# A change to a kernel

A Trainium2 kernel in raw Bass. Each change is traced through the code before it is run; then its result is given, and at the end why.

## The inputs

From the reference program:

~~~python
D_MODEL = 1024
BATCH = 1
SEQ = 512
DEPTH = 2
GRID_W = 64
CTX_LEN = 256
N_MIXERS = 2
N_MLA = (DEPTH + 1) // 2
N_HYENA = DEPTH // 2
MLA_HEADS = 16
QK_NOPE = 64
QK_ROPE = 32
QK_DIM = QK_NOPE + QK_ROPE
V_HEAD = 64
Q_LORA = 512
KV_LORA = 256
ROPE_THETA = 10000.0
Q_BLOCK = 128
HY_BANDS = 16
HY_POS_DIM = 1 + 2 * HY_BANDS
HY_FILTER_HIDDEN = 64
HY_DECAY_SLOW = math.log(100.0) / 1.5
HY_DECAY_FAST = math.log(100.0) / 0.3
HY_FILTER_INIT = 0.02
D_FF = 2816
EPS = 1e-6
F32 = jnp.float32
DEPTH_2 = 1
SSM_WIDTH = D_MODEL // 2
SSM_GROUP_SIZE = 16
SSM_GROUPS = SSM_WIDTH // SSM_GROUP_SIZE
SSM_STATE = 64
DT_MIN = 1e-3
DT_MAX = 1e-1
POOL_WIDTH = D_MODEL // 2
POOL_WINDOWS = (2, 4, 8, 16)
POOL_GROUPS = len(POOL_WINDOWS)
POOL_GROUP = POOL_WIDTH // POOL_GROUPS
N_IN = 2 * SSM_WIDTH + 2 * POOL_WIDTH + 2 * D_MODEL
_drawn_inputs = setup_inputs
def setup_inputs(seed=0):
    out = dict(first_inputs(seed))
    for name, value in second_inputs(seed + 1).items():
        if name != "x":
            out[name + "_2"] = value
    return out
def setup_inputs(seed=0):
    import zlib
    import numpy as np
    out = dict(_drawn_inputs(seed))
    spreads = {}
    factors = {'mla_g_q': 8.0,
     'hy_b_out': 8.0,
     'ffn_conv_b': 2.734,
     'b_in_2': 7.982,
     'ssm_log_dt_2': 45.384,
     'ssm_lam_re_2': 64.0,
     'ssm_lam_im_2': 38.432,
     'ssm_b_re_2': 54.736,
     'ssm_b_im_2': 58.968,
     'ssm_c_re_2': 56.36,
     'ssm_c_im_2': 55.88,
     'ssm_b_glu_2': 54.767}
    for name, (base, spread) in spreads.items():
        noise = np.random.default_rng([zlib.crc32(name.encode()), seed]).standard_normal(out[name].shape)
        drawn = base * np.exp(spread * noise) if base else spread * noise
        out[name] = jnp.asarray(drawn.astype(out[name].dtype))
    for name, factor in factors.items():
        out[name] = (out[name] * factor).astype(out[name].dtype)
    return out
~~~

## The kernel

This version passes the check below. Parts that the changes do not touch are left out, as marked.

~~~python
import math
from contextlib import ExitStack, contextmanager
import numpy as np
import concourse.bass as bass
from concourse import mybir
F32 = mybir.dt.float32
F32R = mybir.dt.float32r
ALU = mybir.AluOpType
ACT = mybir.ActivationFunctionType
AX = mybir.AxisListType
ds = bass.ds
P = 128
D = 1024
L = 512
LC = 256
LK = L + LC
KD = D // P
HEADS = 16
NOPE, ROPE, VH = 64, 32, 64
QL, KVL = 512, 256
DFF = 2816
KF = DFF // P
NUP = 2 * KF
# ... lines 24 to 41 left out
STAGES = [("dq", 4, 8), ("kv", 3, 8), ("head0", 1, 10), ("uv", 2, 8), ("heads", 7, 10), ("wo", 8, 8), ("up0", 44, 8),
# ... lines 43 to 46 left out
HEADS_AT = lambda p: FIRST_TILE["heads"] + p - 1 if p else FIRST_TILE["head0"]
# ... lines 48 to 91 left out
def build(nc, a):
    with ExitStack() as ctx:
# ... lines 94 to 107 left out
        HL = place("HL", [P, KD, L], F32R)
# ... lines 109 to 113 left out
        SC = place("SC", [P, 128], F32)
# ... lines 115 to 117 left out
        RSUM = SC[:, 16:24]
# ... lines 119 to 122 left out
        SL = place("SL", [P, 4, NM], F32)
        PW = place("PW", [P, 2, 4, NM], F32)
        RS = place("RS", [P, 16], F32)
# ... lines 126 to 136 left out
        V = r.put("V", [P, 6, HEADS * VH])
        p_at = r.at
        PR = [r.put(f"PR{i}", [P, 4, LK]) for i in range(2)]
# ... lines 140 to 150 left out
        CQS = [Region(ck_at + 4 * L * i).put(f"CQS{i}", [P, L]) for i in range(4)]
# ... lines 152 to 157 left out
        KPL = [r.put(f"KPL{i}", [P, LK], F32R) for i in range(2)]
# ... lines 159 to 171 left out
        SSQA = r.put("SSQA", [P, LK])
# ... lines 173 to 246 left out
        DROW = r.put("DROW", [1, D])
        assert r.at <= base + 4 * 3 * KD * L
        r = Region(hidl_at + 4 * KF * L)
        WN = [r.put(f"WN{i}", [P, 512]) for i in range(2)]
# ... lines 251 to 255 left out
        UA = r.put("UA", [P, 4, L])
        ZAB = r.put("ZAB", [P, 8, L])
# ... lines 258 to 262 left out
        GAB = r.put("GAB", [P, 16, L])
        PAD = 16
        ub_at = r.at
        UB = r.put("UB", [P, 4, PAD + L])
# ... lines 267 to 290 left out
        HB = SC[:, 104:120]
# ... lines 292 to 300 left out
        PS = ctx.enter_context(nc.psum_tensor("PS", [P, 8, 512], F32))
        def bank(n, w=512):
            return PS[:, n, 0:w]
# ... lines 304 to 309 left out
        tile_hi = sem("tile_hi")
        tile_split = sem("tile_split")
        tile_done = sem("tile_done")
        names = """par_in x_in0 x_in1 ctx_in c_in pack_in fpack_in mk_in0 mk_in1 mk_in2 mk_in3 mod_in0 mod_in1 tab_in
            consts silu_c mod_used mk mk_ev mk_t xadd uvp modx ab stat sqrt nt nh nl xsq fmm fa fsin
            cq_sq sq_add radd latent ckv_ev krot v_ev proj qready kready s_ready smax sexp s_tr pt pv ohi
            olo rcp pnorm resid rsq hin g_in hev hz vp tapmm window pq pqh pql he hs hs_out tv uth utl dft_o hcopy zd inv iev
# ... lines 317 to 319 left out
            half hstat hroot hroot2 hinv hsq2 hdiag hbc hnt hnh hnl rsq2 radd2 xdiag xbc oready dchain achain pchain out_done""".split()
        S = {n: sem("s_" + n) for n in names}
        FROM_ONE = "pt s_tr pv hid ml".split()
        NORMS = ["x0", "ctx", "cq", "ckx", "ckc"]
        NTILES = dict(x0=8, ctx=8, cq=4, ckx=2, ckc=2)
        NINDEX = {n: k for k, n in enumerate(NORMS)}
        NBASE, _n = {}, 0
        for n in NORMS:
            NBASE[n] = _n
            _n += NTILES[n]
        STAT_BANK = dict(x0=4, ctx=6, cq=7, ck=7)
        ROOTS = dict(x0=0, ctx=1, cq=2, ck=3)
        ROOT_AT = dict(x0=slice(0, 4), ctx=slice(4, 6), cq=slice(8, 12), ck=slice(0, 6))
        DIAGONALS = dict(x0=4, ctx=6, cq=10, ck=16)
        FIRST_DIAGONALS, FIRST_SPREADS = 16, 4
        GAIN = dict(x0=lambda k: (AB[:, 0, k:k + 1], AB[:, 1, k:k + 1]),
                    ctx=lambda k: (AB[:, 2, k:k + 1], AB[:, 3, k:k + 1]),
                    cq=lambda k: (par("gq", k), None), ckx=lambda k: (par("gkv", k), None),
# ... lines 338 to 342 left out
            return PS[:, 2 + k % 2, 0:256]
        def running_squares(stage):
            return SSQ[:, :] if stage == "down0" else bank(2)
        TMP_BANKS = dict(x0=(4, 4), ctx=(4, 5), cq=(2, 3), ckx=(2, 3), ckc=(2, 3))
# ... lines 347 to 353 stand in the diff
            return wide(0 if p else 6, LK)
        def half_gain(name, k):
            if name == "n2":
                return GG[:, k:k + 1], None
            return AB[:, 0, k:k + 1], AB[:, 1, k:k + 1]
        OUTS = dict(dq=4, kv=6, uv=12, wo=8, up0=44, down0=8, hyin=24, hyout=8, up1=44, down1=8,
# ... lines 360 to 364 left out
        RBASE = {stage: 10 * n for stage, n in HALVES.values()}
# ... lines 366 to 415 left out
        def pool_hyena(pool, split):
            for j in range(4):
                split("hyin", j)
            with pool.Fori(0, 12) as i:
                for j in range(2):
                    split("hyin", 4 + j, i, 2)
            with pool.Fori(0, 4) as i:
                for j in range(2):
                    split("hyout", j, i, 2)
        def pe_down0(pe, linear, mm3, chunk):
# ... lines 426 to 436 left out
            def filters(i):
# ... lines 438 to 442 left out
                elif i == 2:
# ... lines 444 to 467 left out
        def act_down0(act, squares, load_table):
            def window(n):
                if n >= 2:
                    act.wait_ge(S["pq"], 2 * n - 2)
                act.activation(WN[n % 2][:, :], ADEC[:, 512 * (n // 4):512 * (n // 4) + 512], ACT.Exp,
                               scale=par("tcol", n % 4)).then_inc(S["window"], 1)
            def taps_hi(n):
                if n >= 2:
                    act.wait_ge(tile_done, FILTER_AT[n // 2 - 1] + 1)
                for q, h in enumerate((PH, QH)):
                    act.wait_ge(S["pq"], 2 * n + q + 1)
                    act.copy(h[:, n % 2, :], bank(6 + q)).then_inc(S["pqh"], 1)
            def even_times(c):
                act.wait_ge(tile_done, FILTER_AT[2 * c] + 1)
                for part in range(4):
                    act.copy(HE[:, part, :], bank(2 + part)).then_inc(S["he"], 1)
# ... lines 484 to 489 left out
            act.copy(FW3N[0:HID_F, :], FW3[0:HID_F, :]).then_inc(S["achain"], 1)
            act.activation(FW3N[HID_F:P, :], FW3[HID_F:P, :], ACT.Identity, scale=-1.0).then_inc(S["achain"], 1)
# ... lines 492 to 522 left out
        def dve_down0(dve, link, residual, add_squares, columns):
            def taps(n):
# ... lines 525 to 527 left out
                ins = dve.tensor_tensor(bank(6), bank(6), WN[n % 2][:, :], ALU.mult)
                if k == 0:
                    link(ins)
                    ins = dve.tensor_tensor(PS[0:1, 6, :], PS[0:1, 6, :], DROW[0:1, 512 * c:512 * c + 512], ALU.add)
                ins.then_inc(S["pq"], 1)
# ... lines 533 to 580 left out
        def pe_hyena(pe, linear, first_halves, last_halves, mm3, chunk):
# ... lines 582 to 608 left out
            def back(n):
# ... lines 610 to 613 left out
                elif n >= 4:
                    pe.wait_ge(S["iev"], n - 3)
                for odd in range(2):
                    for m in range(4):
                        f, wave = m // 2, m % 2
                        ins = pe.matmul(PS[:, BACK_BANK[n % 4], 256 * odd:256 * odd + 256],
                                        HS[:, 2 * c + f, 2 * odd + wave, ct * P:(ct + 1) * P],
                                        G[:, 2 * f + wave, 256 * odd:256 * odd + 256], start=m == 0, stop=m == 3)
                ins.then_inc(S["inv"], 1)
# ... lines 623 to 668 left out
        BACK_BANK = (0, 1, 6, 7)
# ... lines 670 to 672 left out
        def act_hyena(act, norm_tail, squares, squares_half, load_table):
            def taken(n):
# ... lines 675 to 681 left out
                for edge, lo, hi in ((0, 1, L - 1), (1, 0, 1), (2, L - 1, L)):
                    ins = act.activation(z[:, lo:hi], src[:, lo:hi], ACT.Identity, scale=par("hcw", 24 + col),
                                         bias=HBC[:, edge, col:col + 1])
                ins.then_inc(S["hev"], 1)
            def values_hi(n):
# ... lines 687 to 689 left out
                act.copy(UTH[:, n % 4, :], bank(6 + n % 2)).then_inc(S["uth"], 1)
            def odd_spectrum(i):
                act.wait_ge(S["dft_o"], i + 1)
                for b, to in ((4, AO), (5, BO)):
                    act.copy(to[:, :], bank(b)).then_inc(S["hcopy"], 1)
            def y_hi(n):
                act.wait_ge(S["iev"], n + 1)
                act.copy(HH[:, n, :], X1[:, n, :]).then_inc(S["yhi"], 1)
# ... lines 698 to 720 left out
            for n in range(19, 23):
                taken(n)
                for k in (2 * (n - 19), 2 * (n - 19) + 1):
                    act.activation(X[:, k, :], X[:, k, :], ACT.Identity, bias=GG[:, k:k + 1], scale=1.0)
# ... lines 725 to 1031 left out
        def clear(act, block):
            act.activation(block, IDENT[:, 0:1].to_broadcast([P, block.shape[1]]), ACT.Identity, scale=0.0
                           ).then_inc(S["zero"], 1)
        def act_drives(act, n):
            if n < 4:
                clear(act, BBD[:, n // 2, 2 * (n % 2):2 * (n % 2) + 2, :, :].rearrange("p s m c -> p (s m c)"))
            if n in (6, 7):
# ... lines 1039 to 1041 left out
                for g in range(2):
                    r = row_half(g)
                    act.copy(BBD[r, part, 0, :, GC * g:GC * g + GC], BC[r, part, :, :]).then_inc(S["bb0"], 1)
# ... lines 1045 to 1047 left out
            if n in (12, 13):
                for k in range(4):
# ... lines 1050 to 1053 left out
                    act.copy(STG[k][:, :], bank(2 + k)).then_inc(S["bt_ev"], 1)
                    act.wait_ge(S["bt_ev"], c + 1)
                    act.dma_start(d_bt[:, c, :], STG[k][:, :]).then_inc(S["bt_out"], 16)
        def act_reads(act, n):
# ... lines 1058 to 1061 left out
            if n in (2, 3):
# ... lines 1063 to 1065 left out
                for g in range(2):
                    r = row_half(g)
                    act.activation(CBD[part][r, 0, :, GC * g:GC * g + GC], SCC[r, part, :, :], ACT.Identity,
                                   scale=-1.0 if part else 1.0).then_inc(S["cb0"], 1)
# ... lines 1070 to 1082 left out
        def waves(act, c):
# ... lines 1084 to 1090 left out
            act.activation(s[:, :], PHA[:, :], ACT.Sin, scale=math.pi).then_inc(S["wv"], 1)
            act.wait_ge(S["wv"], 4 * c + 2)
            act.activation(PHA[:, :], PHB[:, :], ACT.Sin, bias=SC[:, 6:7], scale=-math.pi).then_inc(S["wv"], 1)
            act.activation(co[:, :], PHB[:, :], ACT.Sin, bias=SC[:, 6:7], scale=-TWO_PI).then_inc(S["wv"], 1)
# ... lines 1095 to 1122 left out
        def sp_second(sp, ring):
# ... lines 1124 to 1139 left out
            for st, w in (("zab", "wzab"), ("ga", "wga")):
                with sp.Fori(0, 4) as i:
                    for j in range(2):
                        ring(st, a[w], j, i, 2)
# ... lines 1144 to 1152 left out
        def pool_second(pool, split):
            for st, n in (("in2a", 8), ("zab", 8), ("ga", 8), ("poolw", 1), ("glu", 4), ("gb", 8), ("branch", 8),
                          ("out2", 8)):
                for j in range(n):
                    split(st, j)
        def pe_second(pe, linear, first_halves, last_halves, mm3, chunk):
# ... lines 1159 to 1227 left out
                    pe.wait_ge(S["ybf"], j - 1)
                for k in range(4):
                    m = mm3(bank(GLU_BANK[j]), *chunk(place_of(t), k), YH[:, k, :], YL[:, k, :], k == 0, k == 3)
                m.then_inc(tile_done, 1)
            t = FIRST_TILE["gb"]
# ... lines 1233 to 1239 stand in the diff
            m.then_inc(tile_done, 1)
            for j in range(1, 8):
                fill("gb", j, 24 + j)
            def branches(j, i=0, per=0):
# ... lines 1244 to 1264 left out
        def act_second(act, norm_tail, squares, squares_half, load_table):
            norm_tail("n2")
            def fill(f, stage, j):
                act.wait_ge(tile_done, FIRST_TILE[stage] + j + 1)
                src = bank(first_bank(f))
                if f < 4:
                    ins = act.activation(UA[:, f, :], src, ACT.Identity, bias=par("bin2", f), scale=1.0)
                elif f < 8:
                    ins = act.activation(UB[:, f - 4, PAD:PAD + L], src, ACT.Identity, bias=par("bin2", f + 4), scale=1.0)
                elif f < 16:
                    ins = act.activation(ZAB[:, f - 8, :], src, ACT.Silu,
                                         bias=par("bin2", f - 4 if f < 12 else f), scale=1.0)
                else:
                    ins = act.activation(GAB[:, f - 16, :], src, ACT.Tanh, bias=HB[:, f - 16:f - 15], scale=0.5)
                ins.then_inc(S["p2ev"], 1)
            def pooled_hi(g):
                act.wait_ge(S["pool"], g + 1)
                act.copy(PLH[:, g, :], TY[g % 2][:, :]).then_inc(S["plh"], 1)
# ... lines 1283 to 1294 left out
            for j in range(8):
# ... lines 1296 to 1298 left out
                if j == 4:
                    ssm_out(1)
                    for k in range(4):
                        act.wait_ge(S["gel"], k + 1)
                        act.copy(YH[:, k, :], UA[:, k, :]).then_inc(S["yh"], 1)
            for g in range(4):
                act.wait_ge(S["ybf"], g + 1)
                act.copy(PLH[:, g, :], TY[g % 2][:, :]).then_inc(S["ybh"], 1)
            for j in range(4):
                act.wait_ge(tile_done, FIRST_TILE["glu"] + j + 1)
                act.activation(TS[j][:, :], bank(GLU_BANK[j]), ACT.Tanh, bias=HBG[:, j:j + 1],
                               scale=0.5).then_inc(S["sg"], 1)
            for j in range(4):
# ... lines 1312 to 1315 left out
                act.copy(YAH[:, j, :], TS[j][:, :]).then_inc(S["yah"], 1)
            for j in range(1, 8):
                fill(24 + j, "gb", j)
            with act.Fori(0, 4) as i:
                for j in range(2):
                    act.wait_ge(S["mrg"], i * 2 + (j + 1))
                    act.copy(MH[:, ds(i * 2 + j, 1), :].rearrange("p a n -> p (a n)"), TY[j][:, :]
# ... lines 1323 to 1332 left out
        def dve_second(dve, norm_halves, half_scale, link, add_squares, add_squares_half):
# ... lines 1334 to 1358 left out
            def scan(hh):
                for w in (WA, WB):
                    for mm in range(4):
                        for i2 in range(2):
                            m = 4 * (2 * hh + i2) + mm
                            ins = dve.tensor_tensor_scan(w[:, mm, i2, :], SL[:, 0, m:m + 1].to_broadcast([P, NC5]),
                                                         w[:, mm, i2, :], 0.0, ALU.mult, ALU.add)
                    link(ins)
# ... lines 1367 to 1506 left out
        def _(sp):
# ... lines 1508 to 1531 left out
            ring("dq", a["wdq"], 0)
# ... lines 1533 to 1536 left out
            ring("dq", a["wdq"], 1)
            for c in range(3, 5):
                mod_weights(c)
            ring("dq", a["wdq"], 2)
# ... lines 1541 to 1543 left out
            ring("dq", a["wdq"], 3)
            mod_weights(7)
            sp.dma_start(CTX[:, :, :], a["ctx"]).then_inc(S["ctx_in"], 16)
            for j in range(3):
                ring("kv", a["wdkv"], j)
            ring("head0", a["whead0"], 0)
            for j in range(2):
                ring("uv", a["wuv"], j)
# ... lines 1552 to 1610 left out
        def _(pool):
            pool.memset(ONES[:, :], 1.0).then_inc(S["pchain"], 1)
            pool.memset(SC[:, 0:1], EPS).then_inc(S["pchain"], 1)
            pool.memset(IDENT[:, :], 0.0).then_inc(S["pchain"], 1)
            for k, name in enumerate(FROM_ONE):
                pool.memset(SC[:, 32 + k:33 + k], 0.0).then_inc(S[name], 1)
            pool.wait_ge(S["pchain"], 3)
            pool.affine_select(out=IDENT[:, :], in_=IDENT[:, :], compare_op=ALU.not_equal, fill=1.0,
                               base=0, pattern=[[-1, P]], channel_multiplier=1).then_inc(S["consts"], 1)
            def split_at(t, n, i=0, per=0):
# ... lines 1621 to 1624 left out
                elif t - 1 in OWN_PLACE or t - 2 in OWN_PLACE:
                    pool.wait_ge(tile_done, t - 2)
                elif t >= 2 and t not in OWN_PLACE:
                    pool.wait_ge(tile_done, i * per + (t - 1))
                pool.wait_ge(tile_loaded[t % 2], i * (8 * per) + 16 * (t // 2 + 1))
                if t == FIRST_TILE["gb"]:
# ... lines 1631 to 1637 stand in the diff
                if per:
                    pool.tensor_tensor(SC[0:1, 100:101], ONES[0:1, 0:1], ONES[0:1, 0:1], ALU.add)
                pool.tensor_scalar(WH[s][:, 0:n], raw[:, 0:n], 1.0, 0.0, ALU.mult, ALU.add
                                   ).then_inc(tile_hi, 1)
                pool.wait_ge(tile_hi, i * per + (t + 1))
                pool.tensor_tensor(WL[s][:, 0:n], raw[:, 0:n], WH[s][:, 0:n].bitcast(F32),
# ... lines 1644 to 1654 stand in the diff
                                       ).then_inc(S["pnorm"], 1)
            normalise(0)
            split("heads", 0)
            for p in range(7):
                normalise(2 * p + 1)
                if p < 6:
                    split("heads", 1 + p)
                else:
                    split("wo", 0)
                normalise(2 * p + 2)
            normalise(15)
            split("wo", 1)
            with pool.Fori(0, 3) as i:
                for j in range(2):
                    split("wo", 2 + j, i, 2)
            for l in range(2):
                for j in range(4):
                    split(f"up{l}", j)
                with pool.Fori(0, KF - 2) as i:
                    for j in range(2):
                        split(f"up{l}", 4 + j, i, 2)
                if l == 0:
                    pool_down0(pool, split_at)
                    pool_hyena(pool, split)
                    continue
                with pool.Fori(0, 8) as i:
                    for j in range(2):
                        split(f"down{l}", j, i, 2)
            pool_second(pool, split)
        @block.tensor
        def _(pe):
# ... lines 1686 to 1843 left out
            def query_latent(c, j):
                t = FIRST_TILE["dq"] + c // 2
                if j == 0:
                    pe.wait_ge(tile_split, t + 1)
                    pe.wait_ge(S["nl"], NBASE["x0"] + c + 1)
# ... lines 1849 to 1852 left out
                elif c == KD - 1:
                    m.then_inc(S["latent"], 1)
            def latent_x(j, k0, k1):
                t = FIRST_TILE["kv"] + j
                if k0 == 0:
                    pe.wait_ge(tile_split, t + 1)
                    pe.wait_ge(*((S["ab"], KD), (S["cq_sq"], 1), (S["ckv_ev"], 6))[j])
# ... lines 1860 to 1863 left out
            def latent_ctx(j):
                t = FIRST_TILE["kv"] + j
                pe.wait_ge(*((S["cq_sq"], 2), (S["ckv_ev"], 4), (S["ckv_ev"], 8))[j])
                for k in range(KD):
                    if j == 0:
                        pe.wait_ge(S["nl"], NBASE["ctx"] + k + 1)
# ... lines 1870 to 1905 left out
            stat("ctx", blocks(LC, XSQ[:, 4, 0:LC], XSQ[:, 4, LC:2 * LC]))
            latent_x(0, 4, KD)
            spread("ctx", (6, RTC))
            latent_x(1, 0, 6)
# ... lines 1910 to 1922 stand in the diff
            latent_ctx(2)
            def values(n):
                j, m6 = n // 6, n % 6
# ... lines 1926 to 1933 stand in the diff
                    kh = CKH[:, k, m6 * P:(m6 + 1) * P]
                    kl = CKL[:, k, m6 * P:(m6 + 1) * P]
                    pe.matmul(out, kh, wh, start=k == 0, stop=False)
                    pe.matmul(out, kh, wl, start=False, stop=False)
                    m = pe.matmul(out, kl, wh, start=False, stop=k == 1)
                m.then_inc(*((S["uvp"], 1) if m6 < 5 else (tile_done, 1)))
            def project_keys(p):
                t = HEADS_AT(p)
                b = 0 if p else 6
                if p:
                    pe.wait_ge(S["sexp"], 4 * (2 * p - 1) + 3)
                for c, (lo, hi) in enumerate(((0, L), (L, LK))):
                    if p == 0:
                        pe.wait_ge(S["nl"], NBASE[("ckx", "ckc")[c]] + 2)
# ... lines 1948 to 1951 left out
            def project_query(h, k):
                t = HEADS_AT(h // 2)
                if k == 0:
                    pe.wait_ge(tile_split, t + 1)
                    if h == 2:
                        pe.wait_ge(S["v_ev"], 12)
# ... lines 1958 to 1964 stand in the diff
                    m.then_inc(*((tile_done, 1) if h % 2 else (S["proj"], 1)))
            def score(h, qt):
                hb = h % 2
                if h == 0 and qt == 0:
                    pe.wait_ge(S["krot"], 6)
                if qt == 0:
                    pe.wait_ge(S["qready"], query_at(h) + (2 if hb else 4))
                g = 4 * h + qt
                if g >= 2:
                    pe.wait_ge(S["sexp"], g - 1)
                b = 2 * (qt % 2)
                q = slice(qt * P, (qt + 1) * P)
                for c, (lo, hi) in enumerate(((0, L), (L, LK))):
                    m = mm3(bank(b + c, hi - lo), QRH[:, q], QRL[:, q], KPH[hb][:, lo:hi], KPL[hb][:, lo:hi], True, True)
# ... lines 1979 to 1985 stand in the diff
                                     PR[h % 2][:, qt, kt * P:(kt + 1) * P], IDENT[:, :])
                m.then_inc(S["s_tr"], 1)
            def value(h):
                if h == 0:
                    pe.wait_ge(S["v_ev"], 12)
                if h < 15:
                    pe.wait_ge(S["qready"], query_at(h + 1) + 2)
# ... lines 1993 to 1995 left out
                for kt in range(6):
                    pe.wait_ge(S["pt"], 8 * h + kt + 2)
                    for half in range(2):
                        m = pe.matmul(PS[VH * half:VH * half + VH, 4 + h % 2, 0:256], V[:, kt, v],
                                      PT[:, kt, tok(half)], start=kt == 0, stop=kt == 5)
                m.then_inc(S["pv"], 1)
            def head(h):
                turn(h, 0)
                turn(h, 1)
                for qt in range(4):
                    if h < 15:
                        score(h + 1, qt)
                    if h < 14:
                        project_query(h + 2, qt)
                    turn(h, qt + 2)
                if h < 14 and h % 2 == 0:
                    project_keys(h // 2 + 1)
                value(h)
# ... lines 2014 to 2030 stand in the diff
            for j in range(2):
                linear("wo", j, HH, HL, (S["resid"], 0), heads=j == 0)
            for j in range(2, 6):
                linear("wo", j, HH, HL, (S["resid"], 0))
# ... lines 2035 to 2079 left out
        def _(act):
            def root(name, dn):
# ... lines 2082 to 2087 left out
                act.activation(out, src, ACT.Sqrt, bias=SC[:, 0:1], scale=1.0 / dn).then_inc(S["sqrt"], 1)
            def diagonals(name, dg):
                c = ROOT_AT[name]
                act.wait_ge(S["hinv"], ROOTS[name] + 1)
                for n in range(c.stop - c.start):
                    act.activation(dg[:, P * n:P * n + P], IDENT[:, :], ACT.Identity,
                                   scale=RS[:, c.start + n:c.start + n + 1]).then_inc(S["hdiag"], 1)
            def norm(name, dst, w, shift=0, only=None):
                for k in range(NTILES[name]) if only is None else only:
                    g = NBASE[name] + k
# ... lines 2098 to 2101 left out
                    if bias is None:
                        act.copy(out, src).then_inc(S["nh"], 1)
                    else:
                        act.activation(out, src, ACT.Identity, bias=bias, scale=1.0).then_inc(S["nh"], 1)
# ... lines 2106 to 2109 left out
            act.wait_ge(S["pchain"], 2)
# ... lines 2111 to 2120 left out
            def mod_evict(c):
# ... lines 2122 to 2124 left out
                act.copy(MROW[:, c % 2, :], PS[:, 6, 0:256]).then_inc(S["mk_ev"], 1)
            root("x0", D)
            diagonals("x0", RTA[:, 0:L])
            for c in range(KD):
# ... lines 2129 to 2134 left out
                elif c == 5:
                    load_table(ACT.Sqrt)
                elif c == 6:
# ... lines 2138 to 2143 left out
            def query_input(j):
                if j < 3:
                    act.wait_ge(S["latent"], j + 1)
                else:
                    act.wait_ge(tile_done, FIRST_TILE["dq"] + 4)
                act.copy(C32[:, j, :], bank(j))
                act.activation(CQS[j][:, :], bank(j), ACT.Square).then_inc(S["cq_sq"], 1)
            def key_input(j, lo, hi):
                b = KV_BANK[j, int(lo > 0)]
                if lo == 0:
                    act.wait_ge(S["latent"], 3 + j + 1)
                else:
# ... lines 2156 to 2168 stand in the diff
            root("cq", QL)
            diagonals("cq", SSQA[:, 0:L])
            key_input(1, L, LK)
            norm("cq", CQH, L, only=(0, 1))
            root("ck", KVL)
            diagonals("ck", RTA)
            norm("cq", CQH, L, only=(2, 3))
# ... lines 2176 to 2178 left out
            act.wait_ge(tile_done, FIRST_TILE["kv"] + 3)
            for hb in range(2):
                act.copy(KPH[hb][hi, L:LK], PS[0:P // 2, KV_BANK[2, 1], 0:LC]).then_inc(S["krot"], 1)
            norm("ckc", CKH, LC, shift=L)
            def values(n):
                if n % 6 < 5:
# ... lines 2185 to 2191 stand in the diff
                for hb in range(2):
                    r = slice(NOPE * hb, NOPE * hb + NOPE)
                    act.copy(KPH[hb][0:NOPE, :], keys_wide(p)[r, :]).then_inc(S["kready"], 1)
            def query_hi(h, sem, i=0, per=0):
                act.wait_ge(S["qready"], i * (3 * per) + (query_at(h) + 1))
                act.copy(QRH[:, :], bank(query_bank(h))).then_inc(sem, 1)
            def exponential(h, qt, i=0, per=0):
                if h >= 2:
                    act.wait_ge(S["s_tr"], i * (6 * per) + 6 * (h - 1) + 1)
                c = (4 * h + qt) % 8
                act.wait_ge(S["smax"], i * (4 * per) + (4 * h + qt + 1))
                act.activation(PR[h % 2][:, qt, :], wide(2 * (qt % 2), LK), ACT.Exp, bias=NMX[:, c:c + 1], scale=1.0,
                               accum_out=SUMS[:, c:c + 1]).then_inc(S["sexp"], 1)
            def turn_copy(h, kt, i=0, per=0):
                act.wait_ge(S["s_tr"], i * (6 * per) + (6 * h + kt + 1) + 1)
                if kt == 0:
                    act.wait_ge(S["pv"], i * per + h + 1)
                act.copy(PT[:, kt, :], bank(6 + kt % 2)).then_inc(S["pt"], 1)
            def out_hi(h, i=0, per=0):
                v = slice(VH * (h % 2), VH * (h % 2) + VH)
                act.wait_ge(S["pv"], i * per + (h + 1) + 1)
# ... lines 2213 to 2223 stand in the diff
                    turn_copy(h, kt, i, per)
                    if kt < (4 if h == 14 else 5) and h < 15:
                        exponential(h + 1, kt - 1, i, per)
                if h == 14:
                    exponential(15, 3)
                if h < 14:
                    query_hi(h + 2, S["pt"], i, per)
                if h < 15:
                    normalise(h + 1, i, per)
# ... lines 2233 to 2254 stand in the diff
                    head(h, i, 4)
            for h in range(12, 16):
                head(h)
            def squares(stage, j):
                n = RBASE[stage] // 10
# ... lines 2260 to 2269 left out
            def squares2(j):
                if 2 <= j < 6:
                    act.wait_ge(S["radd2"], j - 1)
                act.activation((bank(3), SQ2[1][:, :], SQ2[0][:, :])[(j > 0) + (j == 6)], X[:, j, :], ACT.Square, scale=par("gfin", j)
                               ).then_inc(S["rsq2"], 1)
            def norm_tail(name):
                stage, n = HALVES[name]
                def last_squares(h):
# ... lines 2278 to 2282 left out
                    if name == "n2":
                        if h == 0:
                            act.wait_ge(S["radd2"], 5)
                        act.activation(SQ2[1][:, tok(h)], X[:, 7, tok(h)], ACT.Square, scale=par("gfin", 7)
                                       ).then_inc(S["rsq2"], 1)
                def root_half(h):
# ... lines 2289 to 2292 left out
                    act.activation(out, src, ACT.Sqrt, bias=SC[:, 0:1], scale=1.0 / D).then_inc(S["hroot"], 1)
                    if name == "n2":
                        act.wait_ge(S["hsq2"], h + 1)
                        act.activation(RS[:, 8 + 2 * h:10 + 2 * h], RS[:, 4 + 2 * h:6 + 2 * h], ACT.Sqrt,
                                       bias=SC[:, 0:1], scale=1.0 / D).then_inc(S["hroot2"], 1)
                def diagonals_half(h):
                    act.wait_ge(S["hinv"], FIRST_SPREADS + 2 * n + h + 1)
                    for b in (2 * h, 2 * h + 1):
                        r = 8 * (name == "n2") + b
                        act.activation(RT[:, P * b:P * b + P], IDENT[:, :], ACT.Identity, scale=RS[:, r:r + 1]
                                       ).then_inc(S["hdiag"], 1)
                def high(k, h):
                    _, bias = half_gain(name, k)
                    act.wait_ge(S["hnt"], 16 * n + 8 * h + k + 1)
                    if bias is None:
                        act.copy(HH[:, k, tok(h)], half_tmp(k, h)).then_inc(S["hnh"], 1)
                    else:
                        act.activation(HH[:, k, tok(h)], half_tmp(k, h), ACT.Identity, bias=bias, scale=1.0
# ... lines 2311 to 2334 left out
            def filter_sines(second):
                act.wait_ge(S["fa"], 2 if second else 1)
                load_table(ACT.Sin)
                if second:
                    act.activation(H2T[HID_F:P, 0:1], ONES[HID_F:P, 0:1], ACT.Identity, scale=0.0).then_inc(S["fsin"], 1)
# ... lines 2340 to 2343 left out
            def ffn_up(l, i, o=0):
                n = KF * l + o
                t = FIRST_TILE[f"up{l}"] + 2 * o
                for half, buf in ((0, ZA), (1, ZG)):
# ... lines 2348 to 2351 left out
                    act.activation(buf[:, :], bank(first_bank(2 * o + half)), ACT.Identity,
                                   scale=par_at("fcw", i + (l * 3 * NUP + NUP + KF * half + o)),
# ... lines 2354 to 2370 left out
                act.copy(HIDH[:, ds(i + o, 1), :].rearrange("p a n -> p (a n)"), HID[:, :]
                         ).then_inc(S["hidh"], 1)
            load_table(ACT.Sqrt)
            for j in range(6):
                squares("wo", j)
                if j == 1:
                    act.wait_ge(S["s5d"], 1)
                    act.activation(s5(SN5), s5(AN5), ACT.Sin).then_inc(S["s5a"], 1)
                    act.activation(s5(HS5), s5(AN5), ACT.Sin, scale=0.5).then_inc(S["s5a"], 1)
# ... lines 2380 to 2418 left out
        def _(dve):
            own = Tally(S["dchain"])
            def link(ins):
                v = own.up()
                ins.then_inc(S["dchain"], 1)
                dve.wait_ge(S["dchain"], v)
            def scale(name):
# ... lines 2426 to 2428 left out
            def norm(name, src, dst_h, dst_l, w, shift=0, between=None):
                def low(k):
                    g = NBASE[name] + k
# ... lines 2432 to 2435 left out
                    if bias is None:
                        ins = dve.tensor_tensor(dst_l[:, k, shift:shift + w], t, hi, ALU.subtract)
                    else:
                        ins = dve.scalar_tensor_tensor(dst_l[:, k, shift:shift + w], t, bias, hi, ALU.add,
                                                       ALU.subtract)
                    ins.then_inc(S["nl"], 1)
                dve.wait_ge(S["hbc"], dict(ctx=2, cq=3, ckx=4, ckc=4)[name])
                for k in range(NTILES[name]):
                    g = NBASE[name] + k
                    if g >= 2:
                        dve.wait_ge(S["nl"], g - 1)
# ... lines 2447 to 2470 left out
            def halve(a, n, m):
                f = XSQ[:, a:8, :].rearrange("p a n -> p (a n)")
                ins = dve.tensor_tensor(f[:, 0:n], f[:, 0:n], f[:, n:2 * n], ALU.add)
                if n > m:
                    link(ins)
                    halve(a, n // 2, m)
                else:
                    ins.then_inc(S["xadd"], 1)
# ... lines 2479 to 2486 left out
            def scaled(c):
                if c:
                    dve.wait_ge(S["nl"], c)
# ... lines 2490 to 2492 left out
            def low(c):
                dve.wait_ge(S["nh"], c + 1)
                dve.scalar_tensor_tensor(HL[:, c, :], bank(4), AB[:, 1, c:c + 1], HH[:, c, :].bitcast(F32), ALU.add,
                                         ALU.subtract).then_inc(S["nl"], 1)
# ... lines 2497 to 2507 left out
            scale("x0")
# ... lines 2509 to 2517 left out
                    mod_columns(c)
                scaled(c)
                low(c)
            dve.wait_ge(S["xsq"], 5)
# ... lines 2522 to 2535 stand in the diff
            norm("cq", C32, CQH, CQL, L, between=lambda: scale("ck"))
            norm("ckx", CK32, CKH, CKL, L)
            norm("ckc", CK32, CKH, CKL, LC, shift=L)
            def turn_keys():
                hi = slice(P // 2, P)
                dve.wait_ge(S["latent"], 6)
                dve.wait_ge(S["nl"], NBASE["ckc"] + 1)
# ... lines 2543 to 2546 left out
            def turned_keys_lo():
                hi = slice(P // 2, P)
                dve.wait_ge(S["krot"], 5)
                for hb in range(2):
                    dve.tensor_tensor(KPL[hb][hi, 0:L], PS[hi, 2, :], KPH[hb][hi, 0:L].bitcast(F32), ALU.subtract)
                for hb in range(2):
                    ins = dve.tensor_tensor(KPL[hb][hi, L:LK], PS[0:P // 2, KV_BANK[2, 1], 0:LC],
                                            KPH[hb][hi, L:LK].bitcast(F32), ALU.subtract)
                ins.then_inc(S["krot"], 1)
# ... lines 2556 to 2564 left out
            def query(h, i=0, per=0):
                if h % 2:
                    dve.wait_ge(tile_done, i * (per // 2) + (HEADS_AT(h // 2) + 1))
                else:
                    dve.wait_ge(S["proj"], i * per + (h + 1))
                b = bank(query_bank(h))
                dve.tensor_tensor(b, b, QTAB[:, :], ALU.mult).then_inc(S["qready"], 1)
            def query_lo(h, i=0, per=0):
                if h < 2:
                    dve.wait_ge(S["kready"], 1 + 3 * h)
                else:
                    dve.wait_ge(S["pt"], i * (8 * per) + (8 * (h - 2) + 8))
                dve.tensor_tensor(QRL[:, :], bank(query_bank(h)), QRH[:, :].bitcast(F32), ALU.subtract
                                  ).then_inc(S["qready"], 1)
# ... lines 2579 to 2585 stand in the diff
                c = (4 * h + qt) % 8
                dve.wait_ge(S["s_ready"], i * (4 * per) + (4 * h + qt + 1))
                dve.tensor_reduce(NMX[:, c:c + 1], wide(2 * (qt % 2), LK), AX.X, ALU.max, negate=True
                                  ).then_inc(S["smax"], 1)
            def inverse_sum(h, qt, i=0, per=0):
                c = (4 * h + qt) % 8
                dve.wait_ge(S["sexp"], i * (4 * per) + (4 * h + qt + 1))
                dve.reciprocal(RSUM[:, c:c + 1], SUMS[:, c:c + 1]).then_inc(S["rcp"], 1)
# ... lines 2594 to 2601 left out
            def head(h, rows, i=0, per=0):
# ... lines 2603 to 2605 left out
                if h < 15:
                    maximum(h + 1, 0, i, per)
                row(0)
                if h < 15:
                    inverse_sum(h + 1, 0, i, per)
                    for qt in (1, 2):
                        maximum(h + 1, qt, i, per)
                    inverse_sum(h + 1, 1, i, per)
                if h % 2 == 0:
                    row(1)
                if h < 15:
                    maximum(h + 1, 3, i, per)
                    inverse_sum(h + 1, 2, i, per)
                if h < 14:
                    query(h + 2, i, per)
                if h < 15:
                    inverse_sum(h + 1, 3, i, per)
                if h < 14:
                    query_lo(h + 2, i, per)
# ... lines 2625 to 2628 left out
                out_lo(h, i, per)
            def pair(p, i=0, per=0):
                m = 4 * p
                head(2 * p, range(m, m + 2), i, 2 * per)
                head(2 * p + 1, range(m + 2, m + 4), i, 2 * per)
# ... lines 2634 to 2651 stand in the diff
            prepare_angles, prepare_scalars, prepare_drives, prepare_reads, phases, sine = dve_setup(dve, link, reduce_angle)
            pair(6)
            head(14, ())
            prepare_angles()
            head(15, ())
# ... lines 2657 to 2709 left out
            def norm_halves(name, second, middle=None):
# ... lines 2711 to 2719 left out
                def low(k, h):
# ... lines 2721 to 2723 left out
                    if bias is None:
                        ins = dve.tensor_tensor(HL[:, k, tok(h)], half_tmp(k, h), hi, ALU.subtract)
                    else:
                        ins = dve.scalar_tensor_tensor(HL[:, k, tok(h)], half_tmp(k, h), bias, hi, ALU.add,
                                                       ALU.subtract)
                    ins.then_inc(S["hnl"], 1)
# ... lines 2730 to 2758 left out
            def ffn_up(l, i, o=0, first=None):
# ... lines 2760 to 2779 left out
                elif l == 0 and o in (3, 7):
                    filter_reduce(PI_A, PI_B)
                elif l == 0 and o in (4, 8):
# ... lines 2783 to 2964 left out
~~~

## The check

Each version is built for the chip and then run in the instruction-level simulator with its race detector on. The run must end, and the outputs must be finite and agree with the reference within bounds. A version can fail by a data race, a semaphore race, a deadlock, NaN or inf, wrong values, a read of memory that it has not written, or a refusal by the build. The simulator fills memory that was never written with NaN and refuses most reads of bytes that still belong to an earlier tile.

## Change 1, to the kernel above

~~~diff
--- before.py
+++ after.py
@@ -347,7 +347,7 @@
         KV_BANK = {(0, 0): 7, (0, 1): 1, (1, 0): 0, (1, 1): 1, (2, 0): 0, (2, 1): 1}
         RT_BANK = dict(x0=5, ctx=6, cq=5, ckx=6, ckc=7)
         def query_bank(h):
-            return 0 if h == 1 else 4 + (h + 1) % 2
+            return 6 if h == 1 else 4 + (h + 1) % 2
         def query_at(h):
             return 6 * (h // 2) + 4 * (h % 2)
         def keys_wide(p):
@@ -1233,7 +1233,7 @@
             for k in range(KD):
                 if k == 0:
                     pe.wait_ge(S["p2ev"], 23)
-                    pe.wait_ge(S["pchain"], 5)
+                    pe.wait_ge(S["pchain"], 8)
                 if k == 4:
                     pe.wait_ge(tile_split, t + 1)
                 m = mm3(bank(first_bank(24)), *chunk(place_of(t), k), HH[:, k, :], HL[:, k, :], k == 0, k == KD - 1)
@@ -1631,7 +1631,7 @@
                     for c in (slice(0, 512), slice(512, 1024)):
                         ins = pool.tensor_scalar(WH[s][:, c], raw[:, c], 1.0, 0.0, ALU.mult, ALU.add)
                         ins.then_inc(*((tile_hi, 1) if c.start else (S["pchain"], 1)))
-                        pool.wait_ge(*((tile_hi, t + 1) if c.start else (S["pchain"], 4)))
+                        pool.wait_ge(*((tile_hi, t + 1) if c.start else (S["pchain"], 7)))
                         ins = pool.tensor_tensor(WL[s][:, c], raw[:, c], WH[s][:, c].bitcast(F32), ALU.subtract)
                         ins.then_inc(*((tile_split, 1) if c.start else (S["pchain"], 1)))
                     return
@@ -1644,11 +1644,21 @@
                                    ALU.subtract).then_inc(tile_split, 1)
             def split(stage, j, i=0, per=0):
                 split_at(FIRST_TILE[stage] + j, CHUNKS[stage] * P, i, per)
-            for st, n in (("dq", 4), ("kv", 3), ("head0", 1), ("uv", 2)):
+            for st, n in (("dq", 4), ("kv", 2)):
+                for j in range(n):
+                    split(st, j)
+            pool.wait_ge(S["cq_sq"], 4)
+            for j in range(1, 4):
+                pool.tensor_tensor(SSQA[:, 0:L], (CQS[0][:, :] if j == 1 else SSQA[:, 0:L]), CQS[j][:, :], ALU.add
+                                   ).then_inc(S["pchain"], 1)
+                if j < 3:
+                    pool.wait_ge(S["pchain"], 3 + j)
+            split("kv", 2)
+            for st, n in (("head0", 1), ("uv", 2)):
                 for j in range(n):
                     split(st, j)
             def normalise(h):
-                for qt in range(3 if h else 4):
+                for qt in range(3 if h else 2):
                     c = (4 * h + qt) % 8
                     pool.wait_ge(S["rcp"], 4 * h + qt + 1)
                     pool.tensor_scalar(PR[h % 2][:, qt, :], PR[h % 2][:, qt, :], RSUM[:, c:c + 1], None, ALU.mult
@@ -1910,13 +1920,13 @@
             latent_ctx(0)
             latent_x(1, 6, KD)
             pe.wait_ge(S["ckv_ev"], 2)
-            pe.wait_ge(S["sq_add"], 4)
+            pe.wait_ge(S["pchain"], 6)
             stat("cq", blocks(L, SSQA))
             latent_ctx(1)
             spread("cq", (5, SSQA[:, 0:L]))
             latent_x(2, 0, 4)
             pe.wait_ge(S["ckv_ev"], 8)
-            pe.wait_ge(S["sq_add"], 5)
+            pe.wait_ge(S["sq_add"], 1)
             stat("ck", blocks(L, SSQK) + blocks(LC, SSQK[:, L:LK], SQT[:, L:LK]))
             latent_x(2, 4, KD)
             spread("ck", (6, RTA[:, 0:L]), (7, RTC))
@@ -1926,8 +1936,11 @@
                 t = FIRST_TILE["uv"] + j
                 if m6 == 0:
                     pe.wait_ge(tile_split, t + 1)
-                pe.wait_ge(*((S["qready"], 2) if n < 2 else (S["v_ev"], n - 1)))
-                out = bank(4 + (n + 1) % 2)
+                if n == 1:
+                    pe.wait_ge(S["qready"], 2)
+                elif n >= 2:
+                    pe.wait_ge(S["v_ev"], n - 1)
+                out = bank(4 + n % 2)
                 for k in range(2):
                     wh = WH[t % 2][:, 512 * k:512 * k + 512]
                     wl = WL[t % 2][:, 512 * k:512 * k + 512]
@@ -1958,7 +1971,7 @@
                     if h >= 2:
                         pe.wait_ge(S["olo"], 2 * h - 4)
                     else:
-                        pe.wait_ge(*((S["sexp"], 3) if h else (S["nl"], NBASE["cq"] + 4)))
+                        pe.wait_ge(*((S["qready"], 4) if h else (S["nl"], NBASE["cq"] + 4)))
                 m = mm3(bank(query_bank(h)), *chunk(place_of(t), 4 * (h % 2) + k), CQH[:, k, :], CQL[:, k, :],
                         k == 0, k == 3)
                 if k == 3:
@@ -1979,7 +1992,9 @@
                 m.then_inc(S["s_ready"], 1)
             def turn(h, kt):
                 if kt == 0:
-                    pe.wait_ge(S["pnorm"], 3 * h + 4)
+                    pe.wait_ge(S["pnorm"], 3 * h + 2)
+                    if h == 0:
+                        pe.wait_ge(S["kready"], 6)
                 pe.wait_ge(S["pt"], 8 * h + max(kt - 1, 0) + 1)
                 for qt in range(4):
                     m = pe.transpose(PS[:, 6 + kt % 2, qt * P:(qt + 1) * P],
@@ -2014,17 +2029,17 @@
             for k in range(4):
                 project_query(0, k)
             project_keys(0)
-            for n in range(3):
+            for n in range(4):
                 values(n)
             score(0, 0)
-            values(3)
+            values(4)
             score(0, 1)
-            values(4)
-            score(0, 2)
-            score(0, 3)
             for k in range(4):
                 project_query(1, k)
-            for n in range(5, 12):
+            score(0, 2)
+            values(5)
+            score(0, 3)
+            for n in range(6, 12):
                 values(n)
             for h in range(HEADS):
                 head(h)
@@ -2156,13 +2171,11 @@
                     act.wait_ge(tile_done, FIRST_TILE["kv"] + j + 1)
                 act.copy(CK32[:, j, lo:hi], bank(b, hi - lo)).then_inc(S["ckv_ev"], 1)
                 act.activation((SSQK, SQT)[j][:, lo:hi], bank(b, hi - lo), ACT.Square).then_inc(S["ckv_ev"], 1)
-            query_input(0)
-            query_input(1)
+            for j in range(4):
+                query_input(j)
             root("ctx", D)
             diagonals("ctx", RTC)
             norm("ctx", HCH, LC)
-            query_input(2)
-            query_input(3)
             key_input(0, 0, L)
             key_input(0, L, LK)
             key_input(1, 0, L)
@@ -2185,7 +2198,7 @@
                     act.wait_ge(S["uvp"], 5 * (n // 6) + n % 6 + 1)
                 else:
                     act.wait_ge(tile_done, FIRST_TILE["uv"] + n // 6 + 1)
-                act.copy(V[:, n % 6, 512 * (n // 6):512 * (n // 6) + 512], bank(4 + (n + 1) % 2)
+                act.copy(V[:, n % 6, 512 * (n // 6):512 * (n // 6) + 512], bank(4 + n % 2)
                          ).then_inc(S["v_ev"], 1)
             def key_hi(p, i=0, per=0):
                 act.wait_ge(S["proj"], i * (2 * per) + (2 * p + 2))
@@ -2213,11 +2226,11 @@
                 for half in range(2):
                     act.copy(HH[v, ds(i * (per // 2) + h // 2, 1), tok(half)].rearrange("p a n -> p (a n)"),
                              PS[VH * half:VH * half + VH, 4 + h % 2, 0:256]).then_inc(S["ohi"], 1)
-            def normalise(h, i=0, per=0):
-                c = (4 * h + 3) % 8
-                act.wait_ge(S["rcp"], i * (4 * per) + (4 * h + 4))
-                act.activation(PR[h % 2][:, 3, :], PR[h % 2][:, 3, :], ACT.Identity, scale=RSUM[:, c:c + 1]
-                               ).then_inc(S["pt"], 2 if h == 15 else 1)
+            def normalise(h, i=0, per=0, qt=3):
+                c = (4 * h + qt) % 8
+                act.wait_ge(S["rcp"], i * (4 * per) + (4 * h + qt + 1))
+                ins = act.activation(PR[h % 2][:, qt, :], PR[h % 2][:, qt, :], ACT.Identity, scale=RSUM[:, c:c + 1])
+                ins.then_inc(*((S["pt"], 2 if h == 15 else 1) if h or per else (S["kready"], 1)))
             def head(h, i=0, per=0):
                 turn_copy(h, 0, i, per)
                 for kt in range(1, 6):
@@ -2233,22 +2246,24 @@
                 if h < 14 and h % 2 == 0:
                     key_hi(h // 2 + 1, i, per // 2)
                 out_hi(h, i, per)
+            query_hi(0, S["kready"])
+            key_hi(0)
             act.wait_ge(S["krot"], 3)
             for hb in range(2):
                 act.copy(KPH[hb][hi, 0:L], PS[hi, 2, :]).then_inc(S["krot"], 1)
-            query_hi(0, S["kready"])
-            key_hi(0)
             act.wait_ge(S["nl"], NBASE["ckc"] + 2)
-            for n in range(3):
+            for n in range(4):
                 values(n)
             exponential(0, 0)
-            values(3)
+            values(4)
             exponential(0, 1)
-            values(4)
+            values(5)
             exponential(0, 2)
             exponential(0, 3)
             query_hi(1, S["kready"])
-            for n in range(5, 12):
+            normalise(0, qt=2)
+            normalise(0)
+            for n in range(6, 12):
                 values(n)
             with act.Fori(0, 3) as i:
                 for h in range(4):
@@ -2522,14 +2537,6 @@
             halve(4, 1024, 512)
             scale("ctx")
             norm("ctx", CTX, HCH, HCL, LC)
-            dve.wait_ge(S["cq_sq"], 4)
-            for j in range(4):
-                if j == 0:
-                    ins = dve.tensor_copy(bank(2), CQS[0][:, :])
-                else:
-                    dve.wait_ge(S["sq_add"], j)
-                    ins = dve.tensor_tensor(SSQA[:, 0:L] if j == 3 else bank(2), bank(2), CQS[j][:, :], ALU.add)
-                ins.then_inc(S["sq_add"], 1)
             dve.wait_ge(S["ckv_ev"], 6)
             dve.tensor_tensor(SSQK[:, 0:L], SSQK[:, 0:L], SQT[:, 0:L], ALU.add).then_inc(S["sq_add"], 1)
             scale("cq")
@@ -2579,7 +2586,7 @@
             def key_lo(p, i=0, per=0):
                 for hb in range(2):
                     r = slice(NOPE * hb, NOPE * hb + NOPE)
-                    dve.wait_ge(S["kready"], i * (2 * per) + (2 * p + 3 + hb if p else 2 + hb))
+                    dve.wait_ge(S["kready"], i * (2 * per) + (2 * p + 5 + hb if p else 2 + hb))
                     dve.tensor_tensor(KPL[hb][0:NOPE, :], keys_wide(p)[r, :], KPH[hb][0:NOPE, :].bitcast(F32),
                                       ALU.subtract).then_inc(S["qready"], 1)
             def maximum(h, qt, i=0, per=0):
@@ -2634,18 +2641,21 @@
                 mod_store(m, 4, i, 4 * per)
                 dve.wait_ge(S["modx"], i * per + (p + 1))
             dve.wait_ge(S["tab_in"], 48)
+            query(0)
             turn_keys()
-            query(0)
+            query_lo(0)
             turned_keys_lo()
-            query_lo(0)
             key_lo(0)
-            for qt in range(4):
-                maximum(0, qt)
-                if qt:
-                    inverse_sum(0, qt - 1)
+            maximum(0, 0)
+            maximum(0, 1)
+            inverse_sum(0, 0)
             query(1)
+            inverse_sum(0, 1)
+            maximum(0, 2)
+            maximum(0, 3)
+            query_lo(1)
+            inverse_sum(0, 2)
             inverse_sum(0, 3)
-            query_lo(1)
             with repeat(dve, 3) as i:
                 pair(0, i, 2)
                 pair(1, i, 2)
~~~

### Trace

1. The diff, in order.
 - `query_bank(1)` goes from PSUM bank 0 to bank 6.
 - The `gb` tile's `pchain` constants go from 4 and 5 to 7 and 8, on Pool and PE.
 - Pool splits `kv` 0 and 1, waits `cq_sq` 4, sums `CQS` into `SSQA` (three `pchain` increments), then splits on. Its `normalise(0)` covers qt 0 and 1 instead of all four.
 - PE `stat("cq")` waits `pchain` 6; `stat("ck")` waits `sq_add` 1.
 - `values` uses bank `4 + n % 2`, with no wait beyond the tile for n = 0.
 - `project_query(1)` waits `qready` 4.
 - `turn` waits `pnorm` 3h+2, and for h = 0 `kready` 6.
 - The PE, ACT and DVE opening orders change.
 - ACT runs all four `query_input` before `root("ctx")`, and normalises qt 2 and 3 of head 0 onto `kready`.
 - The DVE sum block is removed; `key_lo` uses 2p+5+hb.

2. `pchain`. Three memsets give 3. The new adds give 4, 5, 6. Between adds, `pool.wait_ge(S["pchain"], 3 + j)` waits 4 after j=1 and 5 after j=2, so each in-place read of `SSQA` follows the previous write. j=1 reads `CQS[0]` and `CQS[1]`, so `SSQA` is written before it is read. All operands are SBUF fp32, legal on GpSimd, which may not touch PSUM; the old sum's bank 2 is gone. At `gb` the first half makes 7, waited as 7, then 8, waited by PE as 8. The old constants 4 and 5 fit a count of exactly 3 before `gb`, so no other increment intervenes.

3. Does the removed DVE block take needed waits with it? It held `cq_sq` 4, and it preceded DVE's use of banks 2 and 3 as `TMP_BANKS["cq"]`. `norm("cq")` waits `hbc` 3, which follows `spread("cq")`, behind `stat("cq")`, behind `pchain` 6, behind Pool's `cq_sq` 4. ACT's reads of banks 2 and 3 and its writes of `C32` are therefore ordered before. `sq_add` now has one visible increment, the `SSQK` add, and PE waits 1. `diagonals("cq", SSQA[:, 0:L])` overwrites `SSQA` after `hinv`, downstream of the PE read.

4. `CQS` lies at `ck_at`, and the other users of that space are in left-out lines. If one is `CKH`/`CKL`, those are written only after `hbc` 4, which lies behind PE's `stat("cq")` and so behind Pool's reads. `CQS` 2 and 3 and `SSQA` are now written possibly before the ctx norm; what else might share those bytes is not printed, so nothing is concluded from it.

5. Can moving `query_input(2)` and `(3)` ahead of `root("ctx")` block? They need `latent` 3 and `tile_done` 4, from `query_latent`, whose waits are `tile_split` and x0's `nl`. In the printed PE order from `stat("ctx")` on, no `query_latent` appears; the query latents need nothing from the ctx root. Pool's `cq_sq` 4 stands before `split("kv", 2)` (tile 6), but splits of tiles 4 and 5 are already issued, and `query_input` needs neither. No cycle.

6. Bank 4 with `values(0)` lacking a `qready` wait. Earlier users include x0's temporaries (`low` reads `bank(4)`) and ctx temporaries (4, 5). On PE, `project_query(0)` precedes it and waits `nl` NBASE["cq"]+4 = 20, which covers ctx's 8..15 and cq's 16..19. `cq`'s spread is in bank 5, read before that same count. Then `values(1)` writes bank 5, where `query_bank(0)` = 5 lives; it waits `qready` 2, which is `query_lo(0)`, itself behind `query_hi(0)` by `kready` 1. For n≥2, `v_ev` n-1 means values n-2, the same bank, was copied out; ACT reads `bank(4 + n % 2)` too. n=11 ends in bank 5; `project_query(2)` (bank 5) and `value(0)` (bank 4) both wait `v_ev` 12.

7. Bank 6 for query 1. `keys_wide(0)` is banks 6 and 7. The new DVE order gives `qready`: `query(0)` 1, `query_lo(0)` 2, `key_lo(0)` 3 and 4, `query(1)` 5, `query_lo(1)` 6. `project_query(1)` waits 4, so both key halves have been read, by ACT first since `key_lo` waits `kready` 2 and 3. `query_hi(1)` waits `query_at(1)+1` = 5; `score(1, …)` waits 6. Both agree.

8. Who frees bank 6 before `turn(0, 0)` writes it? `kready` runs `query_hi(0)` 1, `key_hi(0)` 2 and 3, `query_hi(1)` 4, `normalise(0, qt=2)` 5, `normalise(0)` 6. Inside `normalise`, `h or per` is 0 for both, so they do increment `kready`. PE waits 6, and ACT's last one waited `rcp` 4, from `inverse_sum(0, 3)`, which stands after `query_lo(1)` on DVE. The PSUM page of the Trainium skill calls the VectorE queue strict FIFO; the VectorE page's stale-read warning concerns a consumer issued with no wait, while here the later op's completion is waited for. The read of bank 6 is over, and bank 7 (`turn(0, 1)`) has been free since `key_lo(0)`.

9. Counts after that. `pnorm`: 2 from head 0, 3 each later, so 3h+2 on `normalise(h)`; PE's constant fits at h=0 (2), h=1 (5), h=15 (47). `pt` starts at 1 and is not touched by head 0's ACT normalisation, so 8h+1 still holds. `key_lo(1)` waits 7 and 8, exactly `key_hi(1)`'s increments after 6; p=2 waits 9 and 10. `query_lo(1)` waits 1+3 = 4, matching `query_hi(1)`. `rcp` order per DVE is qt 0, 1, 2, 3, as ACT and Pool wait.

10. The opening, walked for a cycle.
 - DVE `query(0)` needs `proj` 1. ACT `query_hi(0)` needs `qready` 1; `key_hi(0)` needs `proj` 2.
 - DVE `turn_keys` gives `krot` 3, ACT copies to 5, `turned_keys_lo` gives 6. `query_lo(0)` between them needs only `kready` 1.
 - PE values 0..3 need at most `v_ev` 2; `score(0,0)` needs `krot` 6 and `qready` 4; values 4 needs `v_ev` 3; `score(0,1)` follows; `project_query(1)` follows.
 - DVE maxima 0 and 1 and `inverse_sum(0,0)` need scores 0, 1 and `sexp` 1, then `query(1)` needs `tile_done` 8, PE's next increment. Tile 7 still completes before tile 8, because `values(5)` comes after `project_query(1)`.
 - `score(0,2)` needs `sexp` 1; `values(5)` needs `v_ev` 4; ACT's `values(5)` precedes `exponential(0,2)`, and PE has issued it before `score(0,3)`.
 - `score(0,3)` needs `sexp` 2; `exponential(0,3)` then `query_hi(1)` follow; DVE's `query_lo(1)` waits for that after `maximum(0,3)`. `inverse_sum(0,2)` and `(0,3)` release ACT's normalisations, and values 6..11 run.
 Every wait is met by something earlier.

11. `QRH` and `QRL` reuse: `query_hi(1)` comes after `exponential(0,3)`, which needs `smax` 4, hence `score(0,3)` done. `query_lo(1)` waits on it. The old query is no longer read.

12. `RSUM` columns 2 and 3 are now read by ACT for head 0; they are rewritten by `inverse_sum(2, …)`, behind `score(2, …)`, which PE issues after `turn(0, 0)` and its `kready` 6. Covered.

13. Weighing. No printed count disagrees and no cycle appears. The riskiest new access is query 1 in bank 6 between the key projection and the first transposes; `pe.wait_ge(S["kready"], 6)` closes its far end and `(S["qready"], 4)` its near end. What remains is layout overlap for the earlier `SSQA` and `CQS` writes, in left-out lines. The forecast is a pass.

Verdict before the run: it passes the check (chance of passing: 87 in 100).

### Result

The version passed the check.

## Why change 1 passed

A near version failed with a data race:

~~~text
RaceCondition: Single-core race (core 0)
WRITE(QRH_76) without proper synchronization with prior op READ(QRH_76) which is PE instruction #477, but this WRITE is only synchronized with PE instructions through #472.
Prior Instruction I-2352 :  PE Matmult out=[dt.float32@PS_set+512:[[4096, 128], [1, 256]]] in=[dt.float32r@KPL0_96_set+512:[[768, 128], [1, 256]], dt.float32r@QRH_76_set+256:[[512, 128], [1, 128]]] start_tensor_calc=False stop_tensor_calc=False tile_size=(128, 128) tile_position=(0, 0) 
Current Instruction I-9589 : ACT TensorCopy wait:S[s_qready]>=5 out=[dt.float32r@QRH_76_set:[[512, 128], [1, 512]]] in=[dt.float32@PS_set+3072:[[4096, 128], [1, 512]]]  update:S[s_kready]++1
~~~

From that version to this one:

~~~diff
--- before.py
+++ after.py
@@ -2258,8 +2258,8 @@
             values(4)
             exponential(0, 1)
-            query_hi(1, S["kready"])
             values(5)
             exponential(0, 2)
             exponential(0, 3)
+            query_hi(1, S["kready"])
             normalise(0, qt=2)
             normalise(0)
@@ -2652,7 +2652,7 @@
             query(1)
             inverse_sum(0, 1)
-            query_lo(1)
             maximum(0, 2)
             maximum(0, 3)
+            query_lo(1)
             inverse_sum(0, 2)
             inverse_sum(0, 3)
~~~

The change moves `project_query(1)` ahead of `score(0, 2)` and `score(0, 3)` on PE. `qready` 5, which `query_hi(1)` waits for, therefore no longer implies that head 0's scores are finished with `QRH`. Before the change `project_query(1)` came after `score(0, 3)`, and `query_hi(1)` after `exponential(0, 3)`.

Now only the second protection remains. `exponential(0, 3)` waits `smax` 4, from `maximum(0, 3)`, which waits `s_ready` 4, from `score(0, 3)`. ACT then issues `query_hi(1)`.

The near version put `query_hi(1)` before `exponential(0, 2)`. Its message shows the ACT copy waiting `S[s_qready]>=5` and overwriting `QRH`, while PE #477 reads `QRH` at +256 (columns of qt 2) against `KPL0` at +512: a matmul of `score(0, 2)`. The copy is ordered only through #472, likely the last matmul of `project_query(1)`.

`QRL` has the same hazard. There `query_lo(1)` now stands after `maximum(0, 3)`, which the second hunk restores; that half was not run on its own. The rule, from the code and the message: a single `QRH` may be overwritten only after a wait that covers its last PE reader.

On a chip. No chip run of this version is shown, and a pass in the simulator leaves that open.

The trace in hindsight. The forecast was right. Step 11 decided it: `exponential(0,3)` "needs `smax` 4, hence `score(0,3)` done", which is the order the near version lacked. Recounted against the code: `pchain` 6, 7 and 8; `kready` 6; `key_lo(1)` 7 and 8; `pnorm` 2, 5 and 47; `nl` 20. Step 13 called bank 6 the riskiest access, while the near run shows `QRH` to be a weak place as well. Step 4 rested on left-out layout lines, step 3 on the unseen `hbc` increments and step 10 partly on the unseen end of `turn_keys`. The pass settles the `SSQA` and `CQS` overlap doubt for the simulator only.

To carry over. When a projection is moved ahead of the last reads of a single-buffered operand, check that the copy refilling the operand still waits for something that follows those reads, since the projection's own semaphore no longer does.
